# A change to a kernel

A Trainium2 kernel in raw Bass for eight cores. Each change is traced through the code before it is run; then its result is given, and at the end why.

## The inputs

From the reference program:

~~~python
D_MODEL = 1024
BATCH = 1
SEQ = 512
DEPTH = 2
GRID_W = 64
CTX_LEN = 256
N_MIXERS = 4
MIX_CONV = 0
MIX_POOL = 1
MIX_MLA = 2
MIX_CHUNK = 3
BRANCH = D_MODEL
EPS = 1e-6
CONV_WIDTH = 31
POOL_WINDOWS = (2, 4, 8, 16)
POOL_GROUP = BRANCH // len(POOL_WINDOWS)
MLA_HEADS = D_MODEL // 128
MLA_NOPE = 128
MLA_ROPE = 64
MLA_V = 128
MLA_Q_RANK = 3 * D_MODEL // 8
MLA_KV_RANK = D_MODEL // 4
MLA_KVC = MLA_KV_RANK + MLA_ROPE
MLA_SCALE = (MLA_NOPE + MLA_ROPE) ** -0.5
ROPE_THETA = 10000.0
Q_BLOCK = 128
CHUNK = 128
CHUNK_GROUPS = 8
CHUNK_GC = BRANCH // CHUNK_GROUPS
DEPTH_2 = 1
SB_HEADS = 16
SB_HEAD_DIM = 64
SB_WIDTH = SB_HEADS * SB_HEAD_DIM
RET_HEADS = 4
RET_QK_DIM = 256
RET_V_DIM = 2 * RET_QK_DIM
RET_QK_WIDTH = RET_HEADS * RET_QK_DIM
RET_V_WIDTH = RET_HEADS * RET_V_DIM
N_BRANCH = 2
BLOCK = 128
D_FF = -(-8 * D_MODEL // (3 * 256)) * 256
ROPE_BASE = 10000.0
N_MOD = 6
IN_WIDTH = 3 * SB_WIDTH + 2 * RET_QK_WIDTH + 2 * RET_V_WIDTH + N_BRANCH * D_MODEL
def setup_inputs(seed=0):
    out = dict(first_inputs(seed))
    for name, value in second_inputs(seed + 1).items():
        if name != "x":
            out[name + "_2"] = value
    return out
def setup_inputs(seed=0):
    import zlib
    import numpy as np
    out = dict(_drawn_inputs(seed))
    spreads = {}
    factors = {'norm_g': 3.2,
     'b_mod': 5.792,
     'cv_db': 8.0,
     'cv_ln_g': 7.122,
     'cv_ln_b': 8.0,
     'pl_scale': 5.311,
     'g_norm1_2': 13.561,
     'b_branch_2': 62.926,
     'g_norm2_2': 13.07,
     'g_final_2': 8.145}
    for name, (base, spread) in spreads.items():
        noise = np.random.default_rng([zlib.crc32(name.encode()), seed]).standard_normal(out[name].shape)
        drawn = base * np.exp(spread * noise) if base else spread * noise
        out[name] = jnp.asarray(drawn.astype(out[name].dtype))
    for name, factor in factors.items():
        out[name] = (out[name] * factor).astype(out[name].dtype)
    return out
~~~

## The kernel

This version passes the check below. Parts that the changes do not touch are left out, as marked.

~~~python
from contextlib import ExitStack
import numpy as np
import concourse.bass as bass
from concourse import mybir
P = 128
N_CORES = 8
D = 1024
T = 512
OWN = T // N_CORES
KB = D // P
TB = T // P
TILE_W = 256
CONV_W = 31
PAD = CONV_W // 2
PE_TAPS = (6, 6, 6, 6)
SPLIT_TAPS = ((8, 16), (8, 16), (8, 16), (8, 16))
CONV_STEPS = [2 * (CONV_W - n + 1) for n in PE_TAPS]
CONV_BEFORE = [sum(CONV_STEPS[:j]) for j in range(5)]
POOL_PAD = 8
D_FF = 2816
FFB = D_FF // P
EPS = 1e-6
NEG_BIG = -1e30
SB_SCALE = 64 ** -0.5
RK_SCALE = 256 ** -0.5
RET_HEADS = 4
GROUPS = 4
F32 = mybir.dt.float32
F32R = mybir.dt.float32r
ALU = mybir.AluOpType
ACT = mybir.ActivationFunctionType
N_CONV = 0
N_CONV_OUT = N_CONV + 12
N_POOL = N_CONV_OUT + 4
N_GRP = N_POOL + 8
N_POOL_OUT = N_GRP + 1
N_SB = N_POOL_OUT + 4
WIDE = ("sk", "sv", "rk")
STEPS = ("pick_h", "split", "scores", "after", "attend", "gain2", "rope", "gates", "ret_scores", "turn_h", "mix_h", "drain", "head_squares",
# ... lines 40 to 58 left out
PLAN = plan()
TILES = [(item, part) for item in PLAN if item[0] not in STEPS for part in range(1 if item[0] in WIDE else 2)]
N_TILES = N_SB + len(TILES)
TILE_NO = {item: N_SB + i for i, (item, part) in enumerate(TILES) if part == 0}
WIDE_NO = {item: w for w, item in enumerate(i for i in PLAN if i[0] in WIDE)}
WIDE_TILE = [TILE_NO[item] for item in WIDE_NO]
PARTS = {"pret": 2, "ffo": 3}
def unit_of(item):
    return item[:2] if item[0] in PARTS else item
def is_first(item):
    return item[0] not in PARTS or item[2] == 0
def is_last(item):
    return item[0] not in PARTS or item[2] == PARTS[item[0]] - 1
UNIT_NO = {}
# ... lines 73 to 75 left out
N_BANKS = 4
# ... lines 77 to 83 left out
OWN_KB = KB // 2
def own_blocks(item, part):
    kb = FFB - 2 * KB if item[0] == "ffo" and is_last(item) else KB
    return min(OWN_KB, kb - OWN_KB * part)
def tile_floats(n):
    if n < N_SB or TILES[n - N_SB][0][0] in WIDE:
        return KB * TILE_W
    return own_blocks(*TILES[n - N_SB]) * 2 * TILE_W
RAW_SLOTS = 17
FIRST_SLOTS = (2, 1, 3, 4, 0, 5, 6)
def after_tile(item):
    return TILE_NO[item] + (0 if item[0] in WIDE else 1)
SLOT_OPENS = {after_tile(("rk", 3)) + 8: (7, 8, 9, 10), after_tile(("rg", 3)) + 13: (15, 11, 12, 13, 14),
              after_tile(("rg", 3)) + 18: (16,)}
RAW_SLOT = [n % 2 for n in range(N_SB + 2)]
# ... lines 99 to 103 left out
def raw_slot(n):
    return RAW_SLOT[n]
RAW_USE, RAW_BEFORE = [], []
# ... lines 107 to 112 left out
MOD_G = 512
N_MOD_GROUPS = 12 * D // MOD_G
MOD_CHUNKS = 4
N_CHUNKS = MOD_CHUNKS * N_MOD_GROUPS
FIRST_GROUPS = 4
N_FIRST = MOD_CHUNKS * FIRST_GROUPS
FIRST_RING = 8
CHUNK_RING = 3
MOD_SETS = ((0, 1), (1, 1), (2, 1), (3, 1), (4, 2), (6, 4), (10, 2), (12, 4), (16, 6), (22, 2))
MAX_SET = 6
M_CONV_GATE, M_POOL_NORM, M_POOL_GATE, M_MIX_NORM, M_FFN_NORM, M_FFN_GATE = (i + 1 for i in range(4, 10))
def set_of(g):
    return max(i for i, (first, _) in enumerate(MOD_SETS) if first <= g)
PAD_C = 31
PAD_W = 2 * PAD_C + 1
COLS = {}
# ... lines 129 to 134 left out
N_COLS = _at
C_MEAN, C_EYE, C_NTRI, C_NONE, C_POOL = (P * i for i in range(5))
C_SEL = C_POOL + 4 * 16
N_CONST = C_SEL + 2 * MAX_SET
O_SEL = 0
O_MASK = O_SEL + N_CORES
O_ROPE = O_MASK + TB * OWN
N_OWN_CONST = O_ROPE + 2 * OWN
def build_program(nc, w_stream, mod_stream, x_in, cols_in, const_in, rope_in, own_in, decay_in, out):
    with ExitStack() as ctx:
        base = 16512
        def place(name, at, n, dt):
            assert at + 4 * n <= 229344 - base, (name, at + 4 * n)
            return nc.alloc_sbuf_tensor_at(name, [P, n], dt, offset=base + at)
        def blocks(t, w):
            return t[:, :].rearrange("p (b w) -> p b w", w=w)
        def sem(name):
            return ctx.enter_context(nc.semaphore(name))
        K = 1024
# ... lines 154 to 158 left out
        h_lo = blocks(place("h_lo", 64 * K, 4096, F32R), T)
        x_sb = blocks(place("x_sb", 80 * K, 4096, F32), T)
        rs = place("rs", 96 * K, 512, F32)
        cols = place("cols", 98 * K, N_COLS, F32)
        at = (98 * K + 4 * N_COLS + 31) // 32 * 32
        mods = place("mods", at, 96, F32)
        gp = place("gp", at + 4 * 96, 8, F32)
        at = at + 4 * 120
        mean_m = place("mean_m", at, P, F32)
        pool_edge = place("pool_edge", at + 512, 64, F32)
        eye_r = place("eye_r", at + 768, P, F32R)
# ... lines 170 to 193 left out
        PW = T + 2 * POOL_PAD
# ... lines 195 to 243 left out
        ps = ctx.enter_context(nc.psum_tensor("ps", [P, 2, 2, T], F32))
        at_ps = ctx.enter_context(nc.psum_tensor("at_ps", [P, 4, T], F32))
        ps_tok = ps[:, :, :, :].rearrange("p s m (h c) -> p s (m h) c", c=TILE_W)
        own_ps = [ps[:, s, m, 0:TILE_W] for s in (1, 0) for m in range(2)]
        turn_flat = at_ps[:, 3, 0:TILE_W]
        turn_ps = turn_flat.rearrange("p (b t) -> p b t", t=OWN)
        z_ps = at_ps[:, 0:2, :].rearrange("p b (j c) -> p (b j) c", c=TILE_W)
        z_flat = at_ps[:, 0:2, :].rearrange("p b t -> p (b t)")
        o_ps = at_ps[:, 2, 0:TILE_W].rearrange("p (m c) -> p m c", m=2)
        hk_banks = [[ps[:, 0, r, :] for r in range(2)], [at_ps[:, r, :] for r in range(2)]]
        cols_in_s, const_in_s, own_in_s = sem("cols_loaded"), sem("consts_loaded"), sem("own_consts_loaded")
        x_in_s = [sem(f"x_loaded_{i}") for i in range(4)]
# ... lines 256 to 279 left out
        pick_ready, x_picked, h_picked, h_own_ready, h_ffn_ready = sem("pick_ready"), sem("x_picked"), sem("h_picked"), sem("h_own_ready"), sem("h_ffn_ready")
# ... lines 281 to 298 left out
        SQ_RING = 4
        STAT_BANK = (0, 1, 0, 0)
        def x_count(u, k):
            return 8 * {2: 0, 3: 1}[u] + k + 1
        def mod_col(r, part, k):
            return 24 * r + 8 * part + k
        SHIFT = {0: (0, 0), 2: (1, 0), 3: (2, 0)}
        GAIN = {0: "norm_g", 2: "norm_g", 3: "g_norm1"}
        GAIN_AT = {0: 0, 2: 8, 3: 0}
        NORM_NO = {0: 0, 2: 1, 3: 2}
        FILL = {0: 0, 1: 1, 2: 2, 3: 4}
        GATE = {"conv": (0, 2), "pool": (1, 2)}
        GATE_OUT, GATE_FFN = (2, 2), (3, 2)
        SHIFT_FFN = (3, 0)
        def over(t, n):
            return t.unsqueeze(1).broadcast_to([P, n, t.shape[-1]])
        def along(t, w):
            return t.unsqueeze(2).broadcast_to([P, t.shape[-1], w])
        def high_done(engine, n):
            engine.wait_ge(w_hi_done, n + 1)
        def split_done(engine, n):
            engine.wait_ge(w_lo_done, n + 1)
        def first_slot(c):
            return first_chunk[c % FIRST_RING // 4][:, c % 4]
        def set_ps(n):
            return at_ps[:, 3, TILE_W:TILE_W + 4 * n].rearrange("p (s h i) -> p s h i", s=2, h=2)
        def set_cols(t, first, n):
            if first < FIRST_GROUPS:
                return t[:, 0:16].rearrange("p (h k) -> p k h", h=2)[:, 2 * first:2 * first + 2, :].unsqueeze(3)
            return t[:, 4 * first:4 * (first + n)].rearrange("p (i h s) -> p s h i", h=2, s=2)
        def raw_free(engine, n):
            if n < N_SB:
                split_done(engine, n)
            elif n in WIDE_TILE:
                split_done(engine, N_SB + WIDE_TILE.index(n))
            else:
                engine.wait_ge(tile_done, n + 1)
# ... lines 336 to 341 left out
        def _(sp):
            sp.dma_start(cols[:, :], cols_in).then_inc(cols_in_s, 16)
            sp.dma_start(x_sb[:, 0:2, :], x_in[:, 0:2, :]).then_inc(x_in_s[0], 16)
            sp.dma_start(c_stage[:, :], const_in).then_inc(const_in_s, 16)
            for i in range(1, 4):
                sp.dma_start(x_sb[:, 2 * i:2 * i + 2, :], x_in[:, 2 * i:2 * i + 2, :]).then_inc(x_in_s[i], 16)
            def first_half(n):
                sp.dma_start(raw_at[n][:, 0:1024], w_stream[n, :, 0:1024]).then_inc(first_w_in[n], 16)
            def second_half(n):
                sp.dma_start(raw_at[n][:, 1024:2048], w_stream[n, :, 1024:2048]).then_inc(w_landed[n], 16)
# ... lines 352 to 370 left out
        def _(pool):
            nc.gpsimd.memset(csil[:, :, :, :], 0.0).then_inc(csil_zeroed, 1)
            pool.wait_ge(mods_ready, FIRST_GROUPS)
            def load(c):
                slot = (c - N_FIRST) % CHUNK_RING
                if c >= N_FIRST + CHUNK_RING:
                    pool.wait_ge(mod_read, c - CHUNK_RING + 1)
                pool.dma_start(mod_chunk[:, slot], mod_stream[c // MOD_CHUNKS, c % MOD_CHUNKS]).then_inc(chunk_in[slot], 16)
            for c in range(N_FIRST, N_CHUNKS):
                load(c)
        @block.tensor
        def _(pe):
            def three(out_ap, a_hi, a_lo, b_hi, b_lo, start, stop, inc=None):
                nc.tensor.matmul(out_ap, a_hi, b_hi, start=start, stop=False, skip_group_check=True)
                nc.tensor.matmul(out_ap, a_hi, b_lo, start=False, stop=False, skip_group_check=True)
                last = nc.tensor.matmul(out_ap, a_lo, b_hi, start=False, stop=stop, skip_group_check=True)
                if inc is not None:
                    last.then_inc(inc, 1)
            def split_ready(n):
                high_done(pe, n)
                split_done(pe, n)
            def tile(n, slot, src_hi, src_lo, before_block=None, ks=range(KB), first=True, last=True, finish=True,
                     quarter=None, half_done=None):
                if n != 2:
                    split_ready(n)
                if before_block is None:
                    steps = [(m, k) for m in range(2) for k in ks]
                else:
                    steps = [(m, k) for k in ks for m in range(2)]
                for i, (m, k) in enumerate(steps):
                    if before_block is not None and m == 0:
                        before_block(k)
                    if quarter is not None and i and i % 4 == 0:
                        quarter()
                    c = slice(P * m, P * m + P)
                    inc = (tile_done if m else half_done) if finish and k == ks[-1] else None
                    three(ps[:, slot, m, :], w_hi[:, slot, k, c], w_lo[:, slot, k, c], src_hi[:, k, :], src_lo[:, k, :],
                          first and k == ks[0], last and k == ks[-1], inc)
                if quarter is not None:
                    quarter(True)
            def h_block(fill):
                return lambda k: pe.wait_ge(h_lo_ready, 8 * fill + k + 1)
            def last_stats(u):
                pe.wait_ge(sq_added, 5 * (u - 1))
                pe.wait_ge(root_ready, u)
                nc.tensor.matmul(at_ps[:, 0, :], mean_m[:, :], rs[:, :], start=True, stop=False, skip_group_check=True)
                for k in (6, 7):
                    pe.wait_ge(sq_ready, 8 * u + k + 1)
                    nc.tensor.matmul(at_ps[:, 0, :], mean_m[:, :], sq[:, k % SQ_RING, :], start=False,
                                     stop=(k == 7), skip_group_check=True).then_inc(sq_used, 1)
            def norm_stat(u, k):
                pe.wait_ge(sq_ready, 8 * u + k + 1)
                if u and k == 0:
                    pe.wait_ge(root_ready, u)
                nc.tensor.matmul(at_ps[:, STAT_BANK[u], :], mean_m[:, :], sq[:, k % SQ_RING, :], start=(k == 0),
                                 stop=(k == KB - 1), skip_group_check=True).then_inc(sq_used, 1)
            def mod_step(c):
                g, q = c // MOD_CHUNKS, c % MOD_CHUNKS
                i = set_of(g)
                first, n = MOD_SETS[i]
                if c < N_FIRST:
                    chunk = first_slot(c)
                    pe.wait_ge(first_in[c % FIRST_RING], 16 * (c // FIRST_RING) + 16)
                else:
                    slot, use = (c - N_FIRST) % CHUNK_RING, (c - N_FIRST) // CHUNK_RING
                    chunk = mod_chunk[:, slot]
                    pe.wait_ge(chunk_in[slot], 16 * use + 16)
                begin, end = g == first and q == 0, g == first + n - 1 and q == MOD_CHUNKS - 1
                if begin:
                    pe.wait_ge(mods_ready, i)
                at = PAD_C - (g - first)
                for b in range(2):
                    for half in range(2):
                        t = 32 * (2 * b + half)
                        last = nc.tensor.matmul(at_ps[t:t + 32, 3, 0:TILE_W], csil[:, g // (N_MOD_GROUPS // 2), 2 * q + b, at:at + 32],
                                                chunk[:, b, TILE_W * half:TILE_W * half + TILE_W], start=begin, stop=end,
                                                skip_group_check=True)
                last.then_inc(mod_read, 1)
            def mod_turn(i):
                first, n = MOD_SETS[i]
                pe.wait_ge(mod_copied, i + 1)
                nc.tensor.matmul(set_ps(n), eye_r[:, :].bitcast(F32), set_cols(cols[:, COLS["b_mod"]:COLS["b_mod"] + 96], first, n),
                                 start=True, stop=False, skip_group_check=True)
                for s in range(2):
                    last = nc.tensor.matmul(set_ps(n)[:, s], mod_copy[:, P * s:P * s + P], mod_sel[:, :, 0:n], start=False, stop=s == 1,
                                            skip_group_check=True)
                last.then_inc(mod_summed, 1)
            mod_at = [N_FIRST, FIRST_GROUPS]
            def mod_quarter(last=False):
                c, i = mod_at
                if i == len(MOD_SETS):
                    return
                end = MOD_CHUNKS * sum(MOD_SETS[i])
                if c == end:
                    mod_turn(i)
                    mod_at[1] = i + 1
                    return
                mod_step(c)
                mod_at[0] = c + 1
                if last and (c + 1) % MOD_CHUNKS:
                    mod_step(c + 1)
                    mod_at[0] = c + 2
            def update_tiles(n0, fill, u, src_hi=h_hi, src_lo=h_lo, ready=None):
                for j in range(4):
                    tile(n0 + j, (n0 + j) % 2, src_hi, src_lo, ready if j == 0 else None, quarter=mod_quarter,
                         half_done=half_ready if j == 3 else None)
                last_stats(u)
            pe.wait_ge(consts_done, 1)
            for k in range(KB):
                norm_stat(0, k)
            def first_mods(q):
                for c in range(MOD_CHUNKS * q, MOD_CHUNKS * q + MOD_CHUNKS):
                    mod_step(c)
            def first_tile(n, q, between=None):
                if q < 2:
                    pe.wait_ge(first_w_hi, n + 1)
                    pe.wait_ge(first_w_lo, n + 1)
                else:
                    split_ready(n)
                for k in (2 * q, 2 * q + 1):
                    pe.wait_ge(h_lo_ready, k + 1)
                    for m in range(2):
                        c = slice(P * m, P * m + P)
                        three(ps[:, n, m, :], w_hi[:, n, k, c], w_lo[:, n, k, c], h_hi[:, k, :], h_lo[:, k, :], k == 0, k == KB - 1,
                              tile_done if k == KB - 1 and m == 1 else None)
                    if k % 2 == 0 and between is not None:
                        between()
            pe.wait_ge(csil_done, 2)
            first_mods(0)
            mod_turn(0)
            for q in range(2):
                first_tile(0, q)
                first_mods(q + 1)
                first_tile(1, q, lambda: mod_turn(q + 1))
            first_tile(0, 2, lambda: first_mods(3))
            mod_turn(3)
            first_tile(1, 2)
            for n in range(2):
                first_tile(n, 3)
            def conv_taps(j):
                pe.wait_ge(y_ready, 2 * j + 2)
                pe.wait_ge(diag_ready, 2 * j + 2)
                if j:
                    pe.wait_ge(conv_step, CONV_BEFORE[j])
                for m in range(2):
                    for i in range(PE_TAPS[j]):
                        t = CONV_W - PE_TAPS[j] + i
                        last = nc.tensor.matmul(at_ps[:, 1 + m, :], diag[:, diag_at[j % 2] + PE_TAPS[j] * m + i, :],
                                                ypad[:, m, t:t + T], start=(i == 0), stop=(i == PE_TAPS[j] - 1),
                                                skip_group_check=True)
                    last.then_inc(pe_taps_done, 1)
            def conv_sums(ks):
                for k in ks:
                    pe.wait_ge(conv_step, CONV_BEFORE[k // 2 + 1] - 1 + k % 2)
                    nc.tensor.matmul(at_ps[:, 0, :], mean_m[:, :], y_sb[:, k, :], start=(k == 0), stop=(k == KB - 1),
                                     skip_group_check=True).then_inc(conv_summed, 1)
            def third_ready(k):
                if k == 0:
                    pe.wait_ge(a_copied, 1)
                    pe.wait_ge(first_w_hi, 3)
                    pe.wait_ge(first_w_lo, 3)
                elif k == 4:
                    split_ready(2)
# ... lines 534 to 544 left out
            def square_quarter(last=False):
                mod_quarter(last)
                if squared[0] < KB:
                    for k in range(squared[0], squared[0] + SQ_RING):
                        norm_stat(1, k)
                    squared[0] += SQ_RING
# ... lines 551 to 557 left out
            for g in range(4):
# ... lines 559 to 563 left out
                for m in range(2):
                    out_ap = (ps[:, 1, m, :], at_ps[:, m, :], at_ps[:, 2 + m, :], ps[:, 0, m, :])[g]
                    for k in range(2):
                        c = slice(P * m, P * m + P)
# ... lines 568 to 571 left out
            def turn(u):
                pe.wait_ge(y_copied, u + 1)
                if u:
                    pe.wait_ge(y_taken, u)
                for c in range(2):
                    last = nc.tensor.transpose(turn_flat[:, P * c:P * c + P], y_copy[:, u % 2, P * c:P * c + P],
                                               eye_r[:, :].bitcast(F32))
                last.then_inc(y_turned, 1)
            def own_item(item, src, src0, ready):
# ... lines 581 to 583 left out
                for part in range(2):
# ... lines 585 to 587 left out
                    for kk in range(blocks_here):
# ... lines 589 to 595 left out
                        for ab in range(2):
                            r = slice(OWN * ab, OWN * ab + OWN)
                            last = nc.tensor.matmul(own_ps[bank][r, :], src[:, src0 + k, :],
                                                    raw_own[raw_slot(n)][:, kk, TILE_W * ab:TILE_W * ab + TILE_W],
                                                    start=first, stop=final, skip_group_check=True)
                    last.then_inc(tile_done, 1)
            def wide_tile(item, between):
# ... lines 603 to 632 left out
            def pick_h():
                pe.wait_ge(pick_ready, N_CORES)
                for i, part in enumerate((h_hi, h_lo)):
                    for c in range(N_CORES):
                        last = nc.tensor.matmul(at_ps[:, 0, :].rearrange("p (k t) -> p k t", t=OWN), pick[:, c, :],
                                                part[:, :, OWN * c:OWN * c + OWN], start=i == 0 and c == 0,
                                                stop=i == 1 and c == N_CORES - 1, skip_group_check=True)
                last.then_inc(h_picked, 1)
            def scores(g):
# ... lines 642 to 646 left out
                for j in range(TB):
                    c = slice(P * j, P * j + P)
                    for p in range(2):
                        nc.tensor.matmul(z_ps[:, j, P * p:P * p + P], sbk[:, p, c], sbq[:, 2 * g + p, :],
                                         start=j % 2 == 0 and p == 0, stop=False, skip_group_check=True)
                    last = nc.tensor.matmul(z_ps[:, j, :].rearrange("p (h t) -> p h t", t=OWN), eye_r[:, :],
                                            over(mask_r[:, j, :], 4), start=False, stop=False, skip_group_check=True)
                last.then_inc(z_done, 1)
            def subtract_after(g):
                pe.wait_ge(sp_split, g + 1)
                for part in (sp_hi, sp_lo):
                    for j in range(TB):
                        for j2 in range(j, TB):
                            last = nc.tensor.matmul(z_ps[:, j, :], (ntri_r if j2 == j else none_r)[:, :], part[:, j2, :],
                                                    start=False, stop=False, skip_group_check=True)
                last.then_inc(after_done, 1)
            def attend(g):
                pe.wait_ge(a_exp, g + 1)
                pe.wait_ge(kv_first, 2 * g + 2)
                pe.wait_ge(kv_second, 2 * g + 2)
                if g:
                    pe.wait_ge(o_copied, 2 * g)
                for p in range(2):
                    c = slice(P * p, P * p + P)
                    for j in range(TB):
                        last = nc.tensor.matmul(o_ps[:, p, :], sbv[:, j, c], att[:, j, c], start=p == 0 and j == 0,
                                                stop=p == 1 and j == TB - 1, skip_group_check=True)
                last.then_inc(o_done, 1)
            def ret_scores(h):
# ... lines 676 to 681 left out
                for j in range(TB):
                    for c in range(2):
                        k = slice(P * j, P * j + P)
                        last = nc.tensor.matmul(at_ps[:, h % 2, OWN * j:OWN * j + OWN], rk[h % 2][:, c, k], rq[:, h, c, :],
                                                start=j == 0 and c == 0, stop=j == TB - 1 and c == 1, skip_group_check=True)
                last.then_inc(s_done, 1)
            def turn_h(q):
# ... lines 689 to 695 left out
                for r in range(2):
                    bank = hk_banks[q % 2][r]
                    for i in range(4):
                        tb, c = 2 * r + i // 2, i % 2
                        for part in (h_hi, h_lo):
                            last = nc.tensor.matmul(bank[:, P * i:P * i + P], part[:, 2 * q + c, P * tb:P * tb + P], eye_r[:, :],
                                                    start=i == 0 and part is h_hi, stop=i == 3 and part is h_lo, skip_group_check=True)
                    last.then_inc(hk_turned, 1)
            def mix_h(q):
# ... lines 705 to 711 left out
                for i in range(2):
                    c = slice(P * i, P * i + P)
                    for j in range(TB):
                        last = nc.tensor.matmul(at_ps[:, 2, TILE_W * i:TILE_W * i + TILE_W], hk[q % 2][:, j, c],
                                                s_own[:, j, :, :].rearrange("p h t -> p (h t)"), start=i == 0 and j == 0,
                                                stop=i == 1 and j == TB - 1, skip_group_check=True)
                last.then_inc(mix_done, 1)
            def head_norm(h):
                pe.wait_ge(head_sq_done, h + 1)
                if h >= 2:
                    pe.wait_ge(head_root, h - 1)
                for k in range(4):
                    last = nc.tensor.matmul(at_ps[:, h % 2, 0:OWN], mean_m[:, :], head_sq[:, k, :], start=k == 0, stop=k == 3,
                                            skip_group_check=True)
                last.then_inc(head_stat, 1)
            def own_norm(i):
                if i:
                    pe.wait_ge(xo_root, i)
                for k in range(KB):
                    if k % 4 == 0:
                        pe.wait_ge(xo_sq, 2 * i + k // 4 + 1)
                    last = nc.tensor.matmul(at_ps[:, 2, 0:OWN], mean_m[:, :], t_own[:, k, :], start=k == 0, stop=k == KB - 1,
                                            skip_group_check=True)
                last.then_inc(xo_stat, 1)
            ARRIVAL = {"rv": (mix_copied, 0, 2), "out": (merged, 0, 4), "ff": (h_ffn_ready, 0, 4), "ffo": (y_taken, UNIT_NO[("ff", 0)], 2)}
# ... lines 737 to 751 left out
            def flush():
                if pending is not None:
                    turn(pending)
# ... lines 755 to 789 left out
        def _(act):
            def split(n, slot):
                act.wait_ge(w_landed[slot], (n - slot) * 8 + 16)
                nc.scalar.activation(w_hi[:, slot], w_raw[:, slot], ACT.Copy).then_inc(w_hi_done, 1)
            def done(n):
                act.wait_ge(tile_done, n + 1)
            def squares(u, k, src):
                if u >= 2 and k >= SQ_RING:
                    act.wait_ge(sq_added, 5 * (u - 2) + max(k - SQ_RING, 1))
                elif u >= 2 and k < 2:
                    act.wait_ge(sq_used, 16 + 2 * (u - 2))
                elif u < 2 and 8 * u + k >= SQ_RING:
                    act.wait_ge(sq_used, 8 * u + k - SQ_RING + 1)
                nc.scalar.activation(sq[:, k % SQ_RING, :], src, ACT.Square).then_inc(sq_ready, 1)
            def log_table():
                nc.scalar.preload_act_table_set("natural_log_exp_and_others")
            def inverse_root(u):
                log_table()
                act.wait_ge(sq_used, 8 * u + 8 if u < 2 else 16 + 2 * (u - 1))
                nc.scalar.activation(rs[:, :], at_ps[:, STAT_BANK[u], :], ACT.Ln, bias=eps_c[:, 0:1]).then_inc(root_ready, 1)
                act.wait_ge(root_ready, u + 1)
                nc.scalar.activation(rs[:, :], rs[:, :], ACT.Exp, scale=-0.5).then_inc(rs_ready, 1)
            def norm_hi(u, n_free, ks=range(KB)):
                r, part = SHIFT[u]
                idx = NORM_NO[u]
                if n_free:
                    done(n_free - 1)
                for k in ks:
                    act.wait_ge(t_ready, 8 * idx + k + 1)
                    c = mod_col(r, part, k)
                    nc.scalar.activation(h_hi[:, k, :], sa[:, k % 4, :], ACT.Identity,
                                         bias=mods[:, c:c + 1]).then_inc(h_hi_ready, 1)
            def update_steps(n0, u):
                for j in range(4):
# ... lines 824 to 830 left out
                    for m in range(2):
                        act.wait_ge(x_updated, x_count(u, 2 * j + m))
                        squares(u, 2 * j + m, x_sb[:, 2 * j + m, :])
                inverse_root(u)
            def copy_set(i):
                first, n = MOD_SETS[i]
                act.wait_ge(mod_read, MOD_CHUNKS * (first + n))
                act.wait_ge(mod_summed, i)
                nc.scalar.activation(mod_copy[:, :], at_ps[:, 3, 0:TILE_W], ACT.Copy).then_inc(mod_copied, 1)
            def take_set(i):
                first, n = MOD_SETS[i]
                act.wait_ge(mod_summed, i + 1)
                nc.scalar.activation(set_cols(mods, first, n), set_ps(n), ACT.Copy).then_inc(mods_ready, 1)
            act.wait_ge(cols_in_s, 16)
            act.wait_ge(csil_zeroed, 1)
            for i, name in enumerate(("c", "c_2")):
                nc.scalar.activation(csil[:, i, :, PAD_C], cols[:, COLS[name]:COLS[name] + 8], ACT.Silu).then_inc(csil_done, 1)
            act.wait_ge(pads_done, 1)
            for k in range(KB):
                if k % 2 == 0:
                    act.wait_ge(x_in_s[k // 2], 16)
                squares(0, k, x_sb[:, k, :])
            inverse_root(0)
            def first_hi(n):
                act.wait_ge(first_w_in[n], 16)
                nc.scalar.activation(w_hi[:, n, 0:4], w_raw[:, n, 0:4], ACT.Copy).then_inc(first_w_hi, 1)
            def second_hi(n):
                act.wait_ge(w_landed[n], 16)
                nc.scalar.activation(w_hi[:, n, 4:8], w_raw[:, n, 4:8], ACT.Copy).then_inc(w_hi_done, 1)
# ... lines 860 to 866 left out
            for j in range(4):
# ... lines 868 to 887 left out
                for m in range(2):
                    for i in range(PE_TAPS[j]):
                        c = COLS["dw"] + CONV_W * (2 * j + m) + CONV_W - PE_TAPS[j] + i
                        last = nc.scalar.activation(diag[:, diag_at[j % 2] + PE_TAPS[j] * m + i, :],
                                                    eye_r[:, :].bitcast(F32), ACT.Copy, scale=cols[:, c:c + 1])
                    last.then_inc(diag_ready, 1)
                if j in (1, 3):
                    take_set(4 + j // 2)
            act.wait_ge(mod_read, N_FIRST)
            def gate(j):
                n = N_CONV + 8 + j
                done(n)
                nc.scalar.activation(gs_sb[:, 2 * j:2 * j + 2, :], ps[:, n % 2], ACT.Silu).then_inc(gs_ready, 1)
                if j == 1:
                    copy_set(6)
                split(n + 2, n % 2)
                if j == 1:
                    take_set(6)
# ... lines 906 to 911 left out
            def ln_activate(k):
                act.wait_ge(ln_t, k + 1)
                c = COLS["cv_ln_b"] + k
                nc.scalar.activation(sa[:, k % 4, :], sa[:, k % 4, :], ACT.Silu, bias=cols[:, c:c + 1]).then_inc(ln_silu, 1)
            ln_activate(0)
            for k in range(KB):
# ... lines 918 to 960 left out
            def wide_split(w):
                n = WIDE_TILE[w]
                done(WIDE_TILE[w - 2])
                act.wait_ge(w_landed[raw_slot(n)], 16 * RAW_USE[n])
                nc.scalar.activation(w_hi[:, (w + 1) % 2], raw_wide[raw_slot(n)], ACT.Copy).then_inc(w_hi_done, 1)
            def wide_first(item):
                kind, i, w = item[0], item[1], WIDE_NO[item]
                if kind == "rk":
                    return
                act.wait_ge(block_done, w + 1)
                if i:
                    act.wait_ge(z_done if kind == "sk" else o_done, i)
                if kind == "sk":
                    nc.scalar.activation(sbk[:, 0, :], ps[:, 0, 0, :], ACT.Copy).then_inc(kv_first, 1)
                else:
                    nc.scalar.activation(sbv[:, 0:2, :], ps_tok[:, 0, 0:2, :], ACT.Copy).then_inc(kv_first, 1)
            def copy_out(item):
                u = UNIT_NO[unit_of(item)]
                if u >= 2:
                    act.wait_ge(y_turned, u - 1)
                nc.scalar.activation(y_copy[:, u % 2, :], own_ps[UNIT_BANK[unit_of(item)]], ACT.Copy).then_inc(y_copied, 1)
# ... lines 982 to 994 left out
            def softplus_log(g):
                act.wait_ge(z_done, g + 1)
                if g:
                    act.wait_ge(o_done, g)
                nc.scalar.activation(z_tmp[:, :], z_flat, ACT.Abs).then_inc(stick_step, 1)
                act.wait_ge(stick_step, 2 * g + 1)
                nc.scalar.activation(z_tmp[:, :], z_tmp[:, :], ACT.Exp, scale=-1.0).then_inc(stick_step, 1)
                act.wait_ge(stick_step, 2 * g + 2)
                nc.scalar.activation(z_tmp[:, :], z_tmp[:, :], ACT.Ln, bias=1.0).then_inc(stick_ln, 1)
            def attended(g):
                act.wait_ge(o_done, g + 1)
                for half in range(2):
                    r = slice(64 * half, 64 * half + 64)
                    nc.scalar.activation(osb[r, 2 * g:2 * g + 2, :], o_ps[r, :, r], ACT.Copy).then_inc(o_copied, 1)
            def inverse_own(src, dst, scale, stat, count, root, rs_sem):
                act.wait_ge(stat, count)
                nc.scalar.activation(dst, src, ACT.Ln, scale=scale, bias=eps_c[:, 0:1]).then_inc(root, 1)
                act.wait_ge(root, count)
                nc.scalar.activation(dst, dst, ACT.Exp, scale=-0.5).then_inc(rs_sem, 1)
            pending = later = None
            for item in PLAN:
# ... lines 1016 to 1034 left out
                else:
                    if kind == "pick_h":
                        act.wait_ge(h_picked, 1)
                        nc.scalar.activation(h_own[:, :, :], at_ps[:, 0, :].rearrange("p (k t) -> p k t", t=OWN), ACT.Copy).then_inc(h_own_ready, 1)
                    elif kind == "split":
                        wide_split(item[1])
# ... lines 1041 to 1058 left out
                    elif kind == "mix_h":
                        q = item[1]
                        act.wait_ge(mix_done, q + 1)
                        nc.scalar.activation(mix[:, 2 * q:2 * q + 2, :, :], at_ps[:, 2, :].rearrange("p (k h t) -> p k h t", k=2, t=OWN),
                                             ACT.Copy).then_inc(mix_copied, 1)
                    elif kind == "gates" and item[1] == "br":
# ... lines 1065 to 1076 left out
                    elif kind == "head_norm":
                        h = item[1]
                        if h:
                            act.wait_ge(ret_gated, h)
                        inverse_own(at_ps[:, h % 2, 0:OWN], rs_head[:, :], 2.0, head_stat, h + 1, head_root, head_rs)
                    elif kind in ("norm2", "final"):
                        i = ("norm2", "final").index(kind)
                        inverse_own(at_ps[:, 2, 0:OWN], rs_own[:, :], 1.0, xo_stat, i + 1, xo_root, xo_rs)
                        if i == 0:
                            nc.scalar.preload_act_table_set("silu_and_others")
# ... lines 1087 to 1094 left out
        def _(dve):
            def split(n, slot):
                dve.wait_ge(w_hi_done, n + 1)
                nc.vector.tensor_tensor(w_lo[:, slot], w_raw[:, slot], w_hi[:, slot].bitcast(F32), ALU.subtract).then_inc(w_lo_done, 1)
            def done(n):
                dve.wait_ge(tile_done, n + 1)
            def low(dst, src, hi, inc, scale=None):
                if scale is None:
                    nc.vector.tensor_tensor(dst, src, hi.bitcast(F32), ALU.subtract).then_inc(inc, 1)
                else:
                    nc.vector.scalar_tensor_tensor(dst, src, scale, hi.bitcast(F32), ALU.mult, ALU.subtract).then_inc(inc, 1)
            def gain(u):
                idx = NORM_NO[u]
                r, part = SHIFT[u]
                c, g = mod_col(r, part + 1, 0), COLS[GAIN[u]] + GAIN_AT[u]
                dve.wait_ge(mods_ready, {2: M_POOL_NORM, 3: M_MIX_NORM}[u])
                nc.vector.scalar_tensor_tensor(gp[:, :], mods[:, c:c + 8], 1.0, cols[:, g:g + 8], ALU.add,
                                               ALU.mult).then_inc(gp_ready, 1)
                dve.wait_ge(gp_ready, FIRST_GROUPS + idx)
            def root_there(u):
                dve.wait_ge(rs_ready, u + 1)
            def norm(u, ks=range(KB)):
                idx = NORM_NO[u]
                r, part = SHIFT[u]
                def lows(k):
                    dve.wait_ge(h_hi_ready, 8 * FILL[u] + k + 1)
                    c = mod_col(r, part, k)
                    nc.vector.scalar_tensor_tensor(h_lo[:, k, :], sa[:, k % 4, :], mods[:, c:c + 1],
                                                   h_hi[:, k, :].bitcast(F32), ALU.add, ALU.subtract).then_inc(h_lo_ready, 1)
                for k in ks:
                    if k >= 4:
                        dve.wait_ge(h_lo_ready, 8 * FILL[u] + k - 3)
                    nc.vector.scalar_tensor_tensor(sa[:, k % 4, :], x_sb[:, k, :], gp[:, k:k + 1], rs[:, :], ALU.mult,
                                                   ALU.mult).then_inc(t_ready, 1)
                    if k > ks[0]:
                        lows(k - 1)
                lows(ks[-1])
            def add_squares(u, j):
                before = 5 * (u - 2)
                for k in (2 * j, 2 * j + 1):
                    dve.wait_ge(sq_ready, 8 * u + k + 1)
                    if k == 0:
                        continue
                    a, b = sq[:, k % SQ_RING, :], sq[:, 0, :] if k == 1 else rs[:, :]
                    if k > 1:
                        dve.wait_ge(sq_added, before + k - 1)
                    op = nc.vector.tensor_tensor(rs[:, :], a, b, ALU.add)
                    op.then_inc(sq_added, 1)
            def update_steps(n0, u, gate, x0):
                r, part = GATE[gate]
                dve.wait_ge(mods_ready, {"conv": M_CONV_GATE, "pool": M_POOL_GATE}[gate])
                for j in range(4):
# ... lines 1147 to 1149 left out
                    for m in range(2):
# ... lines 1151 to 1155 left out
                        c = mod_col(r, part, k)
                        nc.vector.scalar_tensor_tensor(x_sb[:, k, :], ps[:, n % 2, m, :], mods[:, c:c + 1], x_sb[:, k, :],
                                                       ALU.mult, ALU.add).then_inc(x_updated, 1)
                    if j == 3:
# ... lines 1160 to 1168 left out
            for dst, c in ((eye_r, C_EYE), (ntri_r, C_NTRI), (none_r, C_NONE)):
                nc.vector.tensor_copy(dst[:, :], c_stage[:, c:c + P])
            nc.vector.tensor_copy(mean_m[:, :], c_stage[:, C_MEAN:C_MEAN + P]).then_inc(consts_done, 1)
            def first_lo(n):
                dve.wait_ge(first_w_hi, n + 1)
                nc.vector.tensor_tensor(w_lo[:, n, 0:4], w_raw[:, n, 0:4], w_hi[:, n, 0:4].bitcast(F32), ALU.subtract).then_inc(first_w_lo, 1)
            def second_lo(n, tile):
                dve.wait_ge(w_hi_done, tile + 1)
                nc.vector.tensor_tensor(w_lo[:, n, 4:8], w_raw[:, n, 4:8], w_hi[:, n, 4:8].bitcast(F32), ALU.subtract).then_inc(w_lo_done, 1)
            first_lo(0)
            for q in range(FIRST_GROUPS):
                dve.wait_ge(mod_read, MOD_CHUNKS * (q + 1))
                nc.vector.tensor_copy(mod_copy[:, :], at_ps[:, 3, 0:TILE_W]).then_inc(mod_copied, 1)
                dve.wait_ge(mod_summed, q + 1)
                nc.vector.tensor_copy(set_cols(mods, q, 1), set_ps(1)).then_inc(mods_ready, 1)
                dve.wait_ge(mods_ready, q + 1)
                c, gc = mod_col(0, 1, 2 * q), COLS["norm_g"] + 2 * q
                nc.vector.scalar_tensor_tensor(gp[:, 2 * q:2 * q + 2], mods[:, c:c + 2], 1.0, cols[:, gc:gc + 2],
                                               ALU.add, ALU.mult).then_inc(gp_ready, 1)
                dve.wait_ge(gp_ready, q + 1)
# ... lines 1189 to 1196 left out
            def convolve(j, t0, t1):
                for t in range(t0, t1):
                    for m in range(2):
# ... lines 1200 to 1202 left out
                        if t == 0:
                            nc.vector.tensor_scalar(y_sb[:, k, :], src[:, 0:T], cols[:, w:w + 1], cols[:, db:db + 1],
                                                    ALU.mult, ALU.add).then_inc(conv_step, 1)
                        else:
                            dve.wait_ge(conv_step, CONV_BEFORE[j] + 2 * t + m - 1)
                            nc.vector.scalar_tensor_tensor(y_sb[:, k, :], src[:, t:t + T], cols[:, w + t:w + t + 1],
                                                           y_sb[:, k, :], ALU.mult, ALU.add).then_inc(conv_step, 1)
            for j in range(4):
# ... lines 1211 to 1232 left out
                for m in range(2):
                    dve.wait_ge(pe_taps_done, 2 * j + m + 1)
                    dve.wait_ge(conv_step, CONV_BEFORE[j + 1] - 3 + m)
                    nc.vector.tensor_tensor(y_sb[:, 2 * j + m, :], at_ps[:, 1 + m, :], y_sb[:, 2 * j + m, :],
                                            ALU.add).then_inc(conv_step, 1)
            dve.wait_ge(conv_summed, KB)
            for k in range(KB):
                nc.vector.tensor_tensor(y_sb[:, k, :], y_sb[:, k, :], at_ps[:, 0, :], ALU.subtract).then_inc(centred, 1)
            done(N_CONV_OUT - 2)
            split(N_CONV_OUT, N_CONV_OUT % 2)
            root_there(1)
            def scaled(k):
                if k >= 4:
                    dve.wait_ge(ln_y, k - 3)
                c = COLS["cv_ln_g"] + k
                nc.vector.scalar_tensor_tensor(sa[:, k % 4, :], y_sb[:, k, :], cols[:, c:c + 1], rs[:, :], ALU.mult,
                                               ALU.mult).then_inc(ln_t, 1)
            def gated(k):
                dve.wait_ge(ln_silu, k + 1)
                dve.wait_ge(gs_ready, k // 2 + 1)
                nc.vector.tensor_tensor(y_sb[:, k, :], sa[:, k % 4, :], gs_sb[:, k, :], ALU.mult).then_inc(ln_y, 1)
            def gated_low(k):
                dve.wait_ge(h_hi_ready, 8 + k + 1)
                low(g_lo[:, k, :], y_sb[:, k, :], g_hi[:, k, :], h_lo_ready)
# ... lines 1257 to 1317 left out
            def group_y(k):
                if k == 7:
                    done(N_GRP)
                else:
                    dve.wait_ge(grp_done, k + 1)
                if k >= 4:
                    dve.wait_ge(h_lo_ready, 24 + k - 3)
                src = (ps[:, 1, k % 2, :], at_ps[:, k % 2, :], at_ps[:, 2 + k % 2, :], ps[:, 0, k % 2, :])[k // 2]
                c = COLS["pl_scale"] + k
                nc.vector.scalar_tensor_tensor(sa[:, k % 4, :], src, cols[:, c:c + 1], gs_sb[:, k, :], ALU.mult,
                                               ALU.mult).then_inc(grp_y, 1)
            def group_low(k):
                dve.wait_ge(h_hi_ready, 24 + k + 1)
                low(h_lo[:, k, :], sa[:, k % 4, :], h_hi[:, k, :], h_lo_ready)
# ... lines 1332 to 1339 left out
            def mark(op):
                op.then_inc(own_step, 1)
                step[0] += 1
            def settle():
                dve.wait_ge(own_step, step[0])
# ... lines 1345 to 1348 left out
            PICK_FIRST = 3
            def pick_x(cores):
                for c in cores:
                    src, sel = x_sb[:, :, OWN * c:OWN * c + OWN], own_const[:, O_SEL + c:O_SEL + c + 1]
                    if c == 0:
                        nc.vector.tensor_scalar(x_own[:, :, :], src, sel, None, ALU.mult).then_inc(x_picked, 1)
                    else:
                        dve.wait_ge(x_picked, c)
                        nc.vector.scalar_tensor_tensor(x_own[:, :, :], src, sel, x_own[:, :, :], ALU.mult, ALU.add).then_inc(x_picked, 1)
# ... lines 1358 to 1364 left out
            def wide_split(w):
                slot = raw_slot(WIDE_TILE[w])
                dve.wait_ge(w_hi_done, N_SB + w + 1)
                nc.vector.tensor_tensor(w_lo[:, (w + 1) % 2], raw_wide[slot], w_hi[:, (w + 1) % 2].bitcast(F32),
                                        ALU.subtract).then_inc(w_lo_done, 1)
            def own_shift(shift_col):
                halves = [slice(KB // 2 * i, KB // 2 * i + KB // 2) for i in range(2)]
                for i, ks in enumerate(halves):
                    mark(nc.vector.tensor_tensor(t_own[:, ks, :], x_gain[:, ks, :], over(rs_own[:, :], KB // 2), ALU.mult))
                settle()
                for i, ks in enumerate(halves):
                    nc.vector.tensor_tensor(h_own[:, ks, :], t_own[:, ks, :], along(shift_col[:, ks], OWN), ALU.add).then_inc(h_ffn_ready, 1)
# ... lines 1377 to 1401 left out
            def update_own(u, i, gate):
                c = mod_col(gate[0], gate[1], 4 * i)
                bs = slice(4 * i, 4 * i + 4)
                nc.vector.tensor_tensor(y_sum[:, u % 2], turn_ps, along(mods[:, c:c + 4], OWN), ALU.mult).then_inc(y_taken, 1)
                dve.wait_ge(y_taken, u + 1)
                nc.vector.tensor_tensor(x_own[:, bs, :], x_own[:, bs, :], y_sum[:, u % 2], ALU.add).then_inc(x_new, 1)
                dve.wait_ge(x_new, (0 if gate == GATE_OUT else 2) + i + 1)
                g = COLS["g_final"] + 4 * i
                gain_col = gp2[:, bs] if gate == GATE_OUT else cols[:, g:g + 4]
                mark(nc.vector.tensor_tensor(x_gain[:, bs, :], x_own[:, bs, :], along(gain_col, OWN), ALU.mult))
            def take(item):
# ... lines 1413 to 1416 left out
                if kind == "br":
                    c = COLS["b_branch"] + 4 * i
                    nc.vector.tensor_tensor(gates[:, bs, :], turned, along(cols[:, c:c + 4], OWN), ALU.add).then_inc(y_taken, 1)
                elif kind == "rg":
                    nc.vector.tensor_copy(rg[:, bs, :], turned).then_inc(y_taken, 1)
# ... lines 1422 to 1451 left out
            def decay_scores(h):
                dve.wait_ge(s_done, h + 1)
                if h == 0:
                    dve.wait_ge(decay_in_s, 16)
                nc.vector.tensor_tensor(s_own[:, :, h, :], at_ps[:, h % 2, 0:TB * OWN].rearrange("p (j t) -> p j t", t=OWN),
                                        decay[:, h], ALU.mult).then_inc(s_decayed, 1)
            def gate_head(h):
                dve.wait_ge(head_rs, h + 1)
                dve.wait_ge(gates_done, 2)
                o = o_raw[:, 4 * h:4 * h + 4, :]
                mark(nc.vector.tensor_tensor(o, o, over(rs_head[:, :], 4), ALU.mult))
                settle()
                nc.vector.tensor_tensor(ret[:, 4 * h:4 * h + 4, :], o, rg[:, 4 * h:4 * h + 4, :], ALU.mult).then_inc(ret_gated, 1)
            pending = None
            for item in PLAN:
# ... lines 1467 to 1476 left out
                else:
# ... lines 1478 to 1491 left out
                    elif kind == "gain2":
                        dve.wait_ge(mods_ready, len(MOD_SETS))
                        c, g2 = mod_col(SHIFT_FFN[0], SHIFT_FFN[1] + 1, 0), COLS["g_norm2"]
                        mark(nc.vector.scalar_tensor_tensor(gp2[:, :], mods[:, c:c + KB], 1.0, cols[:, g2:g2 + KB], ALU.add, ALU.mult))
                    elif kind == "turn_h":
                        q = item[1]
# ... lines 1498 to 1513 left out
def _columns(v):
    return np.asarray(v).reshape(-1, P).T
def _weight_tiles(w):
    w = np.asarray(w)
    if w.shape[0] < D:
        w = np.concatenate([w, np.zeros((D - w.shape[0], w.shape[1]), w.dtype)])
    return list(w.reshape(KB, P, -1, TILE_W).transpose(2, 1, 0, 3))
# ... lines 1521 to 1552 left out
def kernel(**inputs):
# ... lines 1554 to 1598 left out
    cols = np.ascontiguousarray(np.concatenate([_columns(vectors[n]) for n in COLS], axis=1))
# ... lines 1600 to 1605 left out
    aps = {k: nc.dram_tensor(k, v.shape, F32, kind="ExternalInput").ap() for k, v in by_core[0].items()}
    out = nc.dram_tensor("out_t", (P, KB, OWN), F32, kind="ExternalOutput").ap()
# ... lines 1608 to 1612 left out
~~~

## The check

Each version is built for the chip and then run in the instruction-level simulator with its race detector on. The run must end, and the outputs must be finite and agree with the reference within bounds. A version can fail by a data race, a semaphore race, a deadlock, NaN or inf, wrong values, a read of memory that it has not written, or a refusal by the build. The simulator fills memory that was never written with NaN and refuses most reads of bytes that still belong to an earlier tile.

## Change 1, to the kernel above

~~~diff
--- before.py
+++ after.py
@@ -470,11 +470,15 @@
                 if last and (c + 1) % MOD_CHUNKS:
                     mod_step(c + 1)
                     mod_at[0] = c + 2
+            def keep_busy(times):
+                for _ in range(times):
+                    nc.tensor.matmul(at_ps[:, 1, 0:N_COLS], mean_m[:, :], cols[:, :], start=True, stop=True, skip_group_check=True)
             def update_tiles(n0, fill, u, src_hi=h_hi, src_lo=h_lo, ready=None):
                 for j in range(4):
                     tile(n0 + j, (n0 + j) % 2, src_hi, src_lo, ready if j == 0 else None, quarter=mod_quarter,
                          half_done=half_ready if j == 3 else None)
                 last_stats(u)
+                keep_busy(4)
             pe.wait_ge(consts_done, 1)
             for k in range(KB):
                 norm_stat(0, k)
~~~

### Trace

1. Hunk one adds `keep_busy(times)`: fp32 matmuls of `mean_m` (stationary) and all of `cols` (moving) into `at_ps[:, 1, 0:N_COLS]`, each with start and stop set and no increment. Hunk two calls `keep_busy(4)` after `last_stats(u)` in `update_tiles`. No semaphore, buffer or shape is otherwise altered.

2. Does the output fit one bank? `at_ps` is `[P, 4, T]` fp32, so index 1 is one 2 KiB bank of 512 columns. The `COLS` lines are left out, so N_COLS is estimated from uses: c and c_2 16, b_mod 96, dw 31*8 = 248, db, ln_g and ln_b 24, norm_g 16 (GAIN_AT 0 and 8), pl_scale 8, g_norm1, g_norm2 and g_final 24, b_branch 16. That gives 448, with 64 columns spare. The exact sum is not printed, but the visible names leave it under 512.

3. Are the operands legal? `mean_m` is `[P, P]` F32 and `cols` is `[P, N_COLS]` F32, both in SBUF from partition 0. `last_stats` pairs the same `mean_m` with the F32 `rs`. K = 128, M = 128 and the output is fp32 in PSUM.

4. Who writes the operands? `mean_m` is written by the DVE copy that increments `consts_done`, and PE runs `pe.wait_ge(consts_done, 1)` before anything else. `cols` is filled whole by `sp.dma_start(cols[:, :], cols_in)` with 16 on `cols_in_s`. ACT waits for 16 before the two Silu instructions that raise `csil_done`; PE waits `csil_done` 2 before `first_mods(0)`. The DMA is therefore ordered before `keep_busy`. Later printed lines only read `cols`, such as `g_final`, so no write races with the added reads.

5. Bank 1 at u = 2: can an earlier reader be active? `conv_taps` filled banks 1 and 2, and DVE adds `at_ps[:, 1 + m, :]` into `y_sb`. For j = 3 those adds are the last of the `conv_step` increments. PE's `conv_sums` at k = 7 waits `CONV_BEFORE[4] - 1 + 1`, the full count, so both reads are complete before PE reaches the update.

6. Bank 1 is also the statistic bank of u = 1: `STAT_BANK = (0, 1, 0, 0)`. ACT reads it in `inverse_root(1)` by the Ln, which makes `root_ready` 2. `last_stats(2)` runs `pe.wait_ge(root_ready, u)` with u = 2. The following Exp reads only `rs`. This possible conflict closes with that wait.

7. Bank 1 at u = 3: the group products put g = 1, m = 1 in `at_ps[:, 1, :]`, and `group_y(3)` reads it on DVE. That read feeds `grp_y`, the high part, then `group_low(3)`, which raises `h_lo_ready`. PE must have the low part for the pool output tiles. The call lines are left out, but `last_stats(3)` also waits `sq_ready` 8*3 + 7 + 1 = 32. That square follows `x_updated`, raised by DVE operations queued after `group_y`; the Trainium skill gives the VectorE queue as strict FIFO. The reader is finished.

8. What runs beside the four matmuls? ACT's `inverse_root(u)` reads `at_ps[:, STAT_BANK[u], :]`, bank 0 for both updates. The PSUM page of the Trainium skill puts collisions and the `first_mm` clear per bank and quadrant, so bank 1 disturbs neither the statistic in bank 0 nor the modulation sums in bank 3. The sets' `csil` groups stay open in bank 3 across quarters, with their bits intact.

9. Is live data in bank 1 lost? After u = 2 the next printed writer is the group product; its start lines are left out. After u = 3, `scores` starts bank 1 with j = 2, p = 0 (`start=j % 2 == 0 and p == 0`), `turn_h` starts at i = 0, and `ret_scores` at j = 0, c = 0. Each rewrites from its own start, clearing bits left by the new matmuls. The u = 1 statistic was already consumed in step 6.

10. Do counts change? The last increment in `last_stats` is attached to the k = 7 matmul, ahead of the new ones, so `sq_used` is the same. ACT starts its Ln without waiting for `keep_busy`. PE's next instructions come only slightly later, and no other engine needs a new signal, so no wait cycle arises.

11. Weighing: the output is never consumed. The riskiest access is the write to bank 1 after ACT's u = 1 statistic read, closed by `pe.wait_ge(root_ready, u)`. The remaining doubt is the unprinted N_COLS and group lines. A pass is forecast.

Verdict before the run: it passes the check (chance of passing: 94 in 100).

### Result

The version passed the check. It also gave the right result on a Trainium2 chip.

## Why change 1 passed

A near version failed with a data race:

~~~text
RaceCondition: Single-core race (core 0)
WRITE(w_raw_5_123) without proper synchronization with prior op READ(x_sb_54) which is PE instruction #1892, but this WRITE is only synchronized with PE instructions through #1888. The current op is SDMA packets on HWDGE queue of SP (qSPDynamicHW) engines 0,1,2,3,4,5,6,7,8,9,10,11,12,13,14,15 (#61 on engine 0).
Prior Instruction I-2750 :  PE Matmult out=[dt.float32@at_ps_set+512:[[2048, 128], [1, 512]]] in=[dt.float32@x_sb_54_set:[[4096, 128], [1, 512]], dt.float32@mean_m_59_set:[[128, 128], [1, 128]]] start_tensor_calc=True stop_tensor_calc=True tile_size=(128, 128) tile_position=(0, 0) 
[cut]
~~~

From that version to this one:

~~~diff
--- before.py
+++ after.py
@@ -473,5 +473,5 @@
             def keep_busy(times):
                 for _ in range(times):
-                    nc.tensor.matmul(at_ps[:, 1, :], mean_m[:, :], x_sb[:, 0, :], start=True, stop=True, skip_group_check=True)
+                    nc.tensor.matmul(at_ps[:, 1, 0:N_COLS], mean_m[:, :], cols[:, :], start=True, stop=True, skip_group_check=True)
             def update_tiles(n0, fill, u, src_hi=h_hi, src_lo=h_lo, ready=None):
                 for j in range(4):
~~~

The added matmuls signal nothing, so whatever they read must never be rewritten later without an order against PE. That is where the change could most easily have broken. This version reads `cols[:, :]`, which is filled by `sp.dma_start(cols[:, :], cols_in)` and, in the printed lines, only read afterwards. PE passes `pe.wait_ge(csil_done, 2)` before any of the added matmuls, and ACT raises that count only after `act.wait_ge(cols_in_s, 16)`, so the load is ordered before the reads.

The near version read `x_sb[:, 0, :]` instead. Its message reports a write of `w_raw_5_123` by SDMA on SP's queue against PE instruction #1892, a read of `x_sb_54`; the write was synchronized with PE only through #1888. A weight buffer thus reuses bytes of `x_sb`. The gap of four equals the four matmuls of `keep_busy(4)`, so #1888 is likely the last signalling matmul of `last_stats`. The decisive rule comes from the message: a wait on an earlier PE increment does not cover a later PE read without one.

The output in `at_ps` bank 1 is the same in both versions, apart from its width. `pe.wait_ge(root_ready, u)` orders it after ACT's read of the u = 1 statistic.

The trace in hindsight. The forecast was right. Step 4 decided it with "Later printed lines only read `cols`", the property that the near version's `x_sb` lacks. Step 10 correctly left the counts unchanged, but did not draw out that the unsignalled reads are invisible to a later overwrite of their source that has waited only on an earlier PE increment.

Step 2's sum stands: its own list, 16 + 96 + 248 + 24 + 16 + 8 + 24 + 16, is 448. Step 1 is false only in speaking of two hunks: the diff has one hunk, which both adds `keep_busy` and calls it. Nothing in the argument rests on that. N_COLS stays an estimate, since the `COLS` lines are left out; the pass settles that the width was accepted. Steps 7 and 9 leaned partly on left-out group lines.

To carry over. When instructions without an increment are added behind an engine's last signalling one, check that the source they read is not later overwritten, including under another buffer name placed on the same bytes.
